# A change to a kernel

A Trainium2 kernel in Tile. Each change is traced through the code before it is run; then its result is given, and at the end why.

## The inputs

From the reference program:

~~~python
D_MODEL = 1024
BATCH = 1
SEQ = 512
DEPTH = 1
CHUNK = 64
Q_BLOCK = 128
GLA_HEADS = 4
GLA_DK = 64
GLA_DV = 128
GLA_LOWRANK = 16
GLA_TAU = 16.0
FOX_HEADS = 8
FOX_HD = 64
D_FF = 2816
CONV_W = 3
EPS = 1e-6
GLA_WIDTH = GLA_HEADS * GLA_DV
FOX_WIDTH = FOX_HEADS * FOX_HD
IN_SPLITS = (GLA_HEADS * GLA_DK, GLA_HEADS * GLA_DK, GLA_WIDTH, GLA_WIDTH, GLA_LOWRANK,
             FOX_WIDTH, FOX_WIDTH, FOX_WIDTH, FOX_HEADS, D_MODEL, D_MODEL)
IN_COLS = sum(IN_SPLITS)
IN_OFFSETS = tuple(int(v) for v in np.cumsum(IN_SPLITS)[:-1])
kernel_name = 'hybrid_gla_fox_convffn_block'
_drawn_inputs = setup_inputs
def setup_inputs(seed: int = 0) -> dict:
    key = jax.random.key(seed)
    ks = jax.random.split(key, 20)
    L = DEPTH
    nrm = jax.random.normal
    return {
        'x': nrm(ks[0], (BATCH, SEQ, D_MODEL), jnp.float32),
        'norm_mix_g': 1.0 + 0.02 * nrm(ks[1], (L, D_MODEL), jnp.float32),
        'w_in': nrm(ks[2], (L, D_MODEL, IN_COLS), jnp.float32) * D_MODEL ** -0.5,
        'gla_alpha_w2': nrm(ks[3], (L, GLA_LOWRANK, GLA_HEADS * GLA_DK), jnp.float32) * GLA_LOWRANK ** -0.5,
        'gla_alpha_b': 0.1 * nrm(ks[4], (L, GLA_HEADS * GLA_DK), jnp.float32),
        'gla_out_norm_g': 1.0 + 0.02 * nrm(ks[5], (L, GLA_WIDTH), jnp.float32),
        'fox_forget_b': 3.0 + nrm(ks[6], (L, FOX_HEADS), jnp.float32),
        'fox_q_norm_g': 1.0 + 0.02 * nrm(ks[7], (L, FOX_HD), jnp.float32),
        'fox_k_norm_g': 1.0 + 0.02 * nrm(ks[8], (L, FOX_HD), jnp.float32),
        'gate_b': 0.1 * nrm(ks[9], (L, 2, D_MODEL), jnp.float32),
        'w_gla_branch': nrm(ks[10], (L, GLA_WIDTH, D_MODEL), jnp.float32) * GLA_WIDTH ** -0.5,
        'w_fox_branch': nrm(ks[11], (L, FOX_WIDTH, D_MODEL), jnp.float32) * FOX_WIDTH ** -0.5,
        'w_out': nrm(ks[12], (L, D_MODEL, D_MODEL), jnp.float32) * D_MODEL ** -0.5,
        'norm_ffn_g': 1.0 + 0.02 * nrm(ks[13], (L, D_MODEL), jnp.float32),
        'w_up': nrm(ks[14], (L, D_MODEL, 2 * D_FF), jnp.float32) * D_MODEL ** -0.5,
        'conv_w': nrm(ks[15], (L, CONV_W, D_FF), jnp.float32) * CONV_W ** -0.5,
        'conv_b': 0.02 * nrm(ks[16], (L, D_FF), jnp.float32),
        'w_down': nrm(ks[17], (L, D_FF, D_MODEL), jnp.float32) * D_FF ** -0.5,
        'norm_final_g': 1.0 + 0.02 * nrm(ks[18], (D_MODEL,), jnp.float32),
    }
def setup_inputs(seed=0):
    import zlib
    import numpy as np
    out = dict(_drawn_inputs(seed))
    spreads = {}
    factors = {'norm_mix_g': 3.38,
     'gla_alpha_b': 3.805,
     'gla_out_norm_g': 8.0,
     'fox_q_norm_g': 8.0,
     'fox_k_norm_g': 8.0,
     'gate_b': 3.737,
     'norm_ffn_g': 11.284,
     'conv_b': 16.702,
     'norm_final_g': 8.444}
    for name, (base, spread) in spreads.items():
        noise = np.random.default_rng([zlib.crc32(name.encode()), seed]).standard_normal(out[name].shape)
        drawn = base * np.exp(spread * noise) if base else spread * noise
        out[name] = __import__('jax').numpy.asarray(drawn.astype(out[name].dtype))
    for name, factor in factors.items():
        out[name] = (out[name] * factor).astype(out[name].dtype)
    return out
~~~

## The kernel

This version passes the check below. Parts that the changes do not touch are left out, as marked.

~~~python
from contextlib import ExitStack
import concourse.bass as bass
import concourse.tile as tile
from concourse import mybir
from concourse._compat import with_exitstack
from concourse.masks import make_identity
F32 = mybir.dt.float32
F32R = mybir.dt.float32r
BF16 = mybir.dt.bfloat16
I32 = mybir.dt.int32
AF = mybir.ActivationFunctionType
ALU = mybir.AluOpType
AX = mybir.AxisListType
PSUM = bass.MemoryType.PSUM
P = 128
T = 512
NT = T // P
D = 1024
KD = D // P
# ... lines 20 to 23 left out
GH, GDK, GDV, GLR = 4, 64, 128, 16
FH, FD = 8, 64
# ... lines 26 to 29 left out
H = T // 2
KB = NF // 2
NPB = (KB + 1) // 2
# ... lines 33 to 42 left out
    (8, "t10", 5, "t11", 2, "v3"),
)
FIRST = (
    ((0, 0), (1, 0), (0, 2), (1, 2), (2, 0), (3, 0), (0, 1), (1, 1), (2, 1), (3, 1), (2, 2), (3, 2)),
# ... lines 47 to 53 stand in the diff
NRAW = 2
NW = 3
NCL = 2
NSS = (NF - NCL) // 2
WIDE = range(1, NSS - 1)
PRELOADED = 2
SUMS_AT = 6
# ... lines 61 to 70 stand in the diff
    return [wp[i] for i in range(wp.shape[0])]
@with_exitstack
def hybrid_kernel(ctx: ExitStack, tc, xT, xt, wp, wu, wd, wf, wn, pp, aw2, fing, out):
    nc = tc.nc
    mm = nc.tensor.matmul
    cpool = ctx.enter_context(tc.tile_pool(name="cpool", bufs=1))
    wpool = ctx.enter_context(tc.tile_pool(name="wpool", bufs=1))
    banks_of = {}
    es_ps = []
    def psum(keep=0, **tags):
        while len(es_ps) > keep:
            es_ps.pop().close()
        for tag, bufs in tags.items():
            es_ps.append(ExitStack())
            banks_of[tag] = es_ps[-1].enter_context(
                tc.tile_pool(name="ps_" + tag, bufs=bufs, space=PSUM, reuse_waits="tile")
# ... lines 87 to 91 left out
    def pax():
        return bank("ax")
# ... lines 94 to 97 left out
    dpool = ctx.enter_context(tc.tile_pool(name="dpool", bufs=1, space=bass.MemoryType.DRAM))
    wsum = [dpool.tile([P, KB * 512], F32, name=f"wsum{i}") for i in range(4)]
    b11, b12, b21, b22 = (wd[i] for i in range(4))
    down_blocks = [b11, wsum[0], wsum[1], b21, wsum[2], b22, wsum[3]]
    copies_at, adds_at = {}, {}
    def parts_at(at, found, todo):
        parts = [(i, b, slice(j * 1024, min((j + 1) * 1024, KB * 512))) for i, b in todo for j in range(NPB)]
# ... lines 105 to 111 stand in the diff
    def pair_recipes(a, b, places, pair):
        at = {}
        for p, r in pair:
            k11, k21, k12, k22 = (wps[i + r] for i in (a, a + 2, b, b + 2))
            new, before, place = {
# ... lines 117 to 119 left out
            at[p, r] = len(recipes)
            recipes.append((new, at[before, r] if before else None, 1024, place))
        return at
    at_qr = pair_recipes(20, 8, ("rawz", "rawp", "raw"), PAIR)
    at_kv = pair_recipes(16, 12, ("rawz", "raw", "rawp"), PAIR2)
    at_out = {}
    n_gate = 24
    n_out = n_gate + 3 * KD - NEARLY
    o11, o21, o12, o22 = (wps[n_out + 2 * i : n_out + 2 * i + 2] for i in range(4))
    rotation = 0
    def fresh(w):
        nonlocal rotation
        recipes.append((w, None, 1024, "raw" if rotation % 4 > 1 else "rawz"))
        rotation += 1
    at_branch = {}
    for i, w in enumerate(wps[n_gate:n_out]):
        fresh(w)
        c = i - (2 * KD - NEARLY)
        if c >= 0:
            at_branch[c] = len(recipes) - 1
            if c in HELD:
                at_out[1, HELD.index(c)] = len(recipes)
                fresh(o11[HELD.index(c)])
# ... lines 143 to 149 stand in the diff
            recipes.append((new[r], at_out[before, r] if before else None, 1024, place))
    recipes += [(w, None, 1024, "raw" if i > 1 else "rawz") for i, w in enumerate(wps[n_out + 8 :])]
    steps = sorted((7 * g + at, g, p) for g in range(NSS) for p, at in SLOT.items())
    steps = [(g, p) for _, g, p in steps]
    NPLAIN = len(recipes)
    at_step = {}
    def place_of(g, b):
        return f"raw{2 * (g % 2) + (b + g // 2) % 2}"
    last_places = ["raw", place_of(NSS, 0), place_of(NSS, 1), "raw", place_of(NSS + 1, 0), place_of(NSS + 1, 1)]
    last_pieces = []
    for b in down_blocks:
        for i in range(NPB):
            m = min(1024, KB * 512 - i * 1024)
            last_pieces.append((b[:, i * 1024 : i * 1024 + m], None, m, last_places[len(last_pieces) % 6]))
    NP = len(recipes) + len(steps) + len(last_pieces)
    at_last = []
    for g, p in steps:
        u11, u12, u21, u22 = (wu[i][:, g * 1024 : (g + 1) * 1024] for i in range(4))
        new, before, place = {
            1: (u11, None, "raw"), 2: (u21, None, "raw"), 3: (u22, None, place_of(g, 1)), 7: (u12, 3, None),
            5: (u12, None, place_of(g, 0)), 6: (u22, 5, None), 4: (u21, 6, None),
        }[p]
        at_step[g, p] = len(recipes)
        recipes.append((new, at_step[g, before] if before else None, 1024, place))
        if g == NSS - 1 and p in EARLY:
            at_last.append(len(recipes))
            recipes.append(last_pieces[len(at_last) - 1])
    for r in last_pieces[len(at_last) :]:
        at_last.append(len(recipes))
        recipes.append(r)
    then = {}
    def behind(n, *what):
        then.setdefault(n, []).append(what)
    for r in range(2):
        behind(KD + 1, "load", at_qr[5, r])
        behind(KD + 3 + r, "sum", at_qr[5, r], at_qr[1, r])
        behind(at_qr[7, r], "load", at_kv[5, r])
        behind(at_qr[2, 1] + r, "sum", at_kv[5, r], at_kv[1, r])
        for at in (at_kv, at_qr):
            for p, q in ((5, 6), (3, 7), (6, 4)):
# ... lines 190 to 197 stand in the diff
        if g + 1 < NSS:
            if g > 0:
                behind(at_step[g, 2], "sum", at_step[g + 1, 5], at_step[g + 1, 1])
            behind(at_step[g, 1], "load", at_step[g + 1, 1])
            behind(at_step[g, 2], "load", at_step[g + 1, 2])
        if g + 2 < NSS:
            behind(at_step[g, 7], "load", at_step[g + 2, 5])
            behind(at_step[g, 4], "load", at_step[g + 2, 3])
    behind(NPLAIN - 2, "load", at_step[0, 1])
    behind(NPLAIN - 1, "load", at_step[0, 2])
# ... lines 208 to 220 stand in the diff
            raws[n] = rawx_pool[0].tile([P, 1024], F32, tag=place, name="rawx")
        for c in (slice(0, WF // 2), slice(WF // 2, WF)) if n == 0 else (slice(0, m),):
# ... lines 223 to 229 stand in the diff
        if n not in raws:
            load_raw(n)
        raw, m = raws[n], recipes[n][2]
        if n in spare:
            hi, lo = spare[n]()
        else:
            hi = wpool.tile([P, 1024], F32R, tag="wh", name="wh", bufs=NW)
            lo = wpool.tile([P, 1024], F32R, tag="wl", name="wl", bufs=NW)
        if n < KD:
            if n > 0:
                copied[:] = [nc.scalar.copy(out=hi[:, :WF], in_=raw)]
                copied.append(nc.vector.tensor_sub(out=lo[:, :WF], in0=raw, in1=hi[:, :WF].bitcast(F32)))
            else:
                a, b = slice(0, WF // 2), slice(WF // 2, WF)
                nc.vector.tensor_copy(out=hi[:, a], in_=raw[:, a])
                first_copy.append(nc.vector.tensor_sub(out=lo[:, a], in0=raw[:, a], in1=hi[:, a].bitcast(F32)))
                after_first.append(lambda: nc.scalar.copy(out=hi[:, b], in_=raw[:, b]))
                after_first.append(lambda: nc.vector.tensor_sub(out=lo[:, b], in0=raw[:, b], in1=hi[:, b].bitcast(F32)))
        else:
            nc.scalar.copy(out=hi[:, :m], in_=raw[:, :m])
            last_split[:] = [nc.vector.tensor_sub(out=lo[:, :m], in0=raw[:, :m], in1=hi[:, :m].bitcast(F32))]
        splits.append((hi, lo))
        for what, i, *other in then.get(n, ()):
            if what == "load":
                load_raw(i)
            elif what == "add":
                raws[i] = raw
                nc.gpsimd.dma_start(raw, recipes[i][0], accum_op=ALU.add)
            else:
                dma_behind(lo, raws[i], recipes[other[0]][0], accum_op=ALU.add)
        for i, b, c in adds_at.get(n, ()):
            dma_behind(lo, wsum[i][:, c], b[:, c], accum_op=ALU.add)
    def dma_behind(lo, out, in_, **k):
        now = nc.gpsimd.tensor_copy(out=tick, in_=lo[:, 0:1].bitcast(F32))
        with tc.issue_after(now.ins):
            return nc.gpsimd.dma_start(out, in_, **k)
    def split_to(n):
        while len(splits) < min(NP, n):
            split_next()
            load_ahead(len(splits))
            for i, b, c in copies_at.get(len(splits) - 1, ()):
                with tc.issue_after(last_load[0].ins):
                    nc.sync.dma_start(wsum[i][:, c], b[:, c])
    def piece(ahead=NW):
        n = taken[0]
        taken[0] += 1
        split_to(n + ahead + sum(i in spare for i in range(n, n + ahead)))
        return splits[n]
    def mm3(ps, ah, al, bh, bl, start, stop, **k):
        mm(ps, lhsT=ah, rhs=bh, start=start, stop=False, **k)
        mm(ps, lhsT=ah, rhs=bl, start=False, stop=False, **k)
        mm(ps, lhsT=al, rhs=bh, start=False, stop=stop, **k)
    def feature_tile(ps, w, xh, xl, w0=0, nk=KD, m=P):
        wh, wl = w
# ... lines 284 to 286 left out
    def token_group(xh, xl, done, n_pieces=4, per=2, n_ax=0):
        banks = []
        last = n_pieces * per - 1
        for i in range(n_pieces):
            wh, wl = piece()
            for tt in range(NT):
                if i == 0:
                    banks.append(pax() if tt < n_ax else pmm())
# ... lines 295 to 302 left out
    def rsqrt_mean(dst, ssq, n, inv, pool, tag):
# ... lines 304 to 312 left out
        for _ in range(3):
            nc.vector.scalar_tensor_tensor(out=w, in0=dst, scalar=-0.5, in1=dst, op0=ALU.mult, op1=ALU.mult)
            nc.vector.tensor_mul(out=w, in0=w, in1=v)
            nc.vector.scalar_tensor_tensor(out=dst, in0=w, scalar=1.5, in1=dst, op0=ALU.add, op1=ALU.mult)
    warm = pax()
# ... lines 318 to 342 left out
    rt = cpool.tile([P, NT], F32, name="rt")
    rb = cpool.tile([P, T], F32, name="rb")
    cpool.tile([P, 80], F32, name="padc")
    def rms_of_sum(s, dst_t, dst_b, pool, tag, between=lambda: None):
        ps = pax()
        for tt in range(NT):
            mm(ps[:, 2 * tt : 2 * tt + 2], lhsT=s[:, tt * P : (tt + 1) * P], rhs=ones, start=True, stop=True)
        rsqrt_mean(dst_t, ps[:, 0 : 2 * NT : 2], NT, 1.0 / D, pool, tag)
        between()
        spread_rms(dst_t, dst_b)
    def spread_rms(dst_t, dst_b):
        ps = pax()
        for tt in range(NT):
# ... lines 356 to 359 left out
        nc.scalar.copy(out=dst_b, in_=ps)
        return last
    work = []
    def fill(n=1 << 30):
        while n > 0 and work:
# ... lines 365 to 367 left out
            except StopIteration:
                work.pop(0)
# ... lines 370 to 373 left out
    xh, xl = (
        [xab[i][:, k * T : (k + 1) * T] for k in range(KD - 2)] + [c[:, i * T : (i + 1) * T] for c in xc]
        for i in range(2)
# ... lines 377 to 383 stand in the diff
    qpool = es_q.enter_context(tc.tile_pool(name="qpool", bufs=1))
    qf = qpool.tile([P, NT, 512], F32, name="qf")
    kf = qpool.tile([P, NT, 512], F32, name="kf")
    vf = qpool.tile([P, NT, 512], F32, name="vf")
    slabs = [t[:, i] for t in (qf, kf) for i in range(NT)]
# ... lines 389 to 392 left out
    gpool = raw_pools["rawp"] = es_g.enter_context(tc.tile_pool(name="gpool", bufs=1))
    rmask = gpool.tile([P, 2 * NC * CH], BF16, name="rmask")
    nc.gpsimd.memset(rmask, 1.0)
    nc.gpsimd.memset(rmask[:, ::CH], 0.0)
    ssum = gpool.tile([P, T], F32, tag="fsq", name="ssum")
# ... lines 398 to 400 left out
    with tc.issue_after(small.ins):
        nc.scalar.activation(out=warm1, in_=nc.const_aps.tensor(1.0, (P, 2), F32), func=AF.Square)
    first = [pmm(), pmm(), pmm(), pmm(), pax()]
    def first_product(k, i):
        wh, wl = splits[k]
# ... lines 406 to 410 left out
    fgs = gpool.tile([P, 2, T], F32, tag="fgs", name="fgs")
    fgt = gpool.tile([P, 2, T], F32, tag="tz", name="fgt")
    parts = [t[:24, i] for t in (fgs, fgt) for i in range(2)][:3]
    fg = parts[0]
    def narrow_products():
        for k in range(KD):
            q = slice(k % NT * WN, (k % NT + 1) * WN)
            mm(first[4][q], lhsT=wns[:, k], rhs=xrs[k], start=(k < NT), stop=(k >= NT))
        for i, part in enumerate(parts):
            nc.scalar.copy(out=part, in_=first[4][(i + 1) * WN : (i + 1) * WN + 24])
# ... lines 421 to 424 left out
    xin = [gpool.tile([P, K2, T], F32, tag=tag, name=tag) for tag in ("x1", "x2")]
    xrs = [xin[k // K2][:, k % K2] for k in range(KD)]
    for k in range(KD):
        nc.sync.dma_start(xrs[k], xT[:, k, :])
        load_raw(k)
        if k == 3:
            nc.sync.dma_start(vf[:, 0, : KD * WN], wn)
    for k in range(KD):
        high = nc.scalar.activation(out=xh[k], in_=xrs[k], func=AF.Copy, scale=col(C_MIX + k))
        split_next()
        with tc.issue_after(first_copy[-1].ins):
# ... lines 436 to 439 left out
        if k == 0:
            with tc.issue_after(high.ins):
                second = after_first[0]()
            with tc.issue_after(low.ins):
                first_copy.append(after_first[1]())
            with tc.issue_after(second.ins):
                nc.scalar.activation(out=ssum, in_=xrs[k], func=AF.Square)
        else:
            sq = gpool.tile([P, T], F32, tag="sq", name="sq", bufs=2)
# ... lines 449 to 472 left out
    nc.scalar.copy(out=aw2s[0:24], in_=aw2t)
    nc.scalar.copy(out=aw2s[64:88], in_=aw2t)
# ... lines 475 to 485 left out
    early = dpool.tile([P, NEARLY, T], F32, name="early")
# ... lines 487 to 490 left out
    rms_of_sum(ssum, rt, rb, cpool, "r1", between=lambda: last_first(range(4)))
    nc.vector.tensor_mul(out=fg, in0=fg, in1=rb[:24])
    nc.scalar.copy(out=gls[0:24], in_=fg)
    nc.scalar.copy(out=gls[32:56], in_=fg)
    nc.vector.tensor_sub(out=gls[64:88], in0=fg, in1=gls[0:24].bitcast(F32))
    kg = gpool.tile([P, 2, T], F32, tag="kg", name="kg")
    qg = gpool.tile([P, 2, T], F32, tag="qg", name="qg")
    for ps, dst in zip(first, (kg[:, 0, :], kg[:, 1, :], qg[:, 0, :], qg[:, 1, :])):
        nc.vector.tensor_mul(out=dst, in0=ps, in1=rb)
    fill(4)
    tz = gpool.tile([P, 2, T], F32, tag="tz", name="tz")
    mz = gpool.tile([P, 2, T], F32, tag="mz", name="mz")
    ft8, fm8 = (gpool.tile([P, T], F32, tag=tag, name=tag) for tag in ("ft", "fm"))
    ft, fm = ft8[:FH], fm8[:FH]
    for j in range(2):
        pz = pax()
# ... lines 507 to 529 left out
    def load_cb(h, qb):
# ... lines 531 to 533 left out
        with tc.issue_after(last_k.ins):
            nc.gpsimd.tensor_add(out=cb[:, n - P :], in0=cb[:, n - P :], in1=negm)
    e1 = gpool.tile([P, 2, T], F32, name="e1")
    e2 = gpool.tile([P, 2, T], F32, tag="e2", name="e2")
    dec = gpool.tile([P, 2 * NC], F32, name="dec")
# ... lines 539 to 549 left out
    last_k = nc.gpsimd.tensor_mul(out=e2, in0=kg, in1=e2)
    ke = e2
    nc.vector.scalar_tensor_tensor(out=e1, in0=qg, scalar=GDK ** -0.5, in1=e1, op0=ALU.mult, op1=ALU.mult)
    qe = e1
# ... lines 554 to 560 stand in the diff
        )
    def qk_norm(dst, ssq, tts):
        n = len(tts) * FH
        rq = gpool.tile([P, NT * FH], F32, tag="rq", name="rq", bufs=2)[:, :n]
        rsqrt_mean(rq, ssq[:, tts[0] : tts[-1] + 1].rearrange("p a b -> p (a b)"), n, 1.0 / FD, gpool, f"rq{n}")
        for i, tt in enumerate(tts):
            d3 = dst[:, tt, :].rearrange("p (h d) -> p h d", d=FD)
            nc.vector.tensor_mul(
                out=d3, in0=d3, in1=rq[:, i * FH : (i + 1) * FH].unsqueeze(2).broadcast_to([P, FH, FD])
            )
    def gate_tile(put):
        ps = pmm()
        wh, wl = piece()
        for k in range(KD):
            c = slice(k * P, (k + 1) * P)
            mm3(ps, wh[:, c], wl[:, c], xh[k], xl[k], k == 0, k == KD - 1)
            yield
        put(ps)
# ... lines 579 to 585 stand in the diff
        with tc.issue_after(last_v[0].ins):
            nc.scalar.activation(out=xrs[k], in_=xrs[k], func=AF.Copy, scale=col(C_MIX + k))
    h11, h12, h21, h22 = (xin[j][:, :, i * H : (i + 1) * H] for i in range(2) for j in range(2))
    sources = {5: h22, 7: h21, 6: h11, 3: h12}
    pair_ops = {}
    def pair_sums(u, after):
        with tc.issue_after(after.ins):
# ... lines 593 to 601 left out
    def pair_split(p, after, tag, tag_low=None):
        hi = gpool.tile([P, K2, H], F32R, tag=tag, name="h" + tag)
        if tag_low is not None:
            lo = gpool.tile([P, K2, H], F32R, tag=tag_low, name="l" + tag_low)
        else:
            if not lows_left:
                lows = gpool.tile([P, K2, T], F32R, tag="x2", name="lx2")
                lows_left.extend(lows[:, :, i * H : (i + 1) * H] for i in range(2))
            lo = lows_left.pop()
        nc.scalar.copy(out=hi, in_=sources[p])
        with tc.issue_after(after.ins):
            nc.vector.tensor_sub(out=lo, in0=sources[p], in1=hi.bitcast(F32))
        pair_ops[p] = (hi, lo)
    def pair_operand(p, k, t):
        if p in pair_ops:
            return (a[:, k, t] for a in pair_ops[p])
        i, j = {1: (0, 0), 2: (0, 1), 4: (1, 1)}[p]
        t = slice(i * H + t.start, i * H + t.stop)
        return xh[j * K2 + k][:, t], xl[j * K2 + k][:, t]
# ... lines 621 to 626 stand in the diff
            for t2 in range(2):
                if r == 0 and p == 6:
                    banks.setdefault(name, []).append(pmm())
# ... lines 630 to 638 left out
                if r == 1:
                    pair_done(p, t2, ps, ssq, left, right(), final)
                yield
    def pair_done(p, t2, ps, ssq, left, right, final):
        def scaled(out, tt):
            nc.scalar.activation(out=out, in_=ps, func=AF.Copy, scale=rt[:, tt : tt + 1])
        def minus(tt):
            nc.vector.scalar_tensor_tensor(
# ... lines 647 to 653 stand in the diff
        elif p == 1:
            nc.scalar.copy(out=right[:, 2 + t2], in_=ps)
        elif p == 3:
            scaled(left[:, t2], t2)
        elif p == 6:
            nc.vector.tensor_add(out=ps, in0=ps, in1=right[:, 2 + t2])
            minus(t2)
        elif p == 2:
            scaled(right[:, t2], t2)
            final(t2)
        elif p == 7:
            minus(2 + t2)
        else:
            scaled(right[:, 2 + t2], 2 + t2)
            final(2 + t2)
    def silu(tt):
# ... lines 670 to 676 stand in the diff
            load_cb(h, qb)
    late = {}
    qssq, kssq = (gpool.tile([P, NT, FH], F32, name=f"{c}ssq") for c in "qk")
    work += [gate_tile(put_early(i)) for i in range(NEARLY)] + [
        pair_stage(PAIR, qssq, qf, lambda: late["gz"], silu)
    ]
    fill(8)
    gpool.tile([P, 40], F32, name="padg")
    kdt = gpool.tile([P, NT, 2, P], F32, name="kdt")
    for j in range(2):
        pt = pax()
        for tt in range(NT):
            nc.tensor.transpose(pt[:, tt * P : (tt + 1) * P], kd[:, j, tt * P : (tt + 1) * P], ident)
        nc.scalar.copy(out=kdt[:, :, j, :], in_=pt.rearrange("p (t c) -> p t c", c=P))
    prev = gpool.tile([P, 2, NC, GDV], F32, tag="prev", name="prev")
    with tc.issue_after(ready.ins):
        nc.gpsimd.memset(prev[:, :, 0, :], 0.0)
    scs = []
    for i in range(4):
        tag = ("ft", "fm", "sc2", "sc3")[i]
        sc = gpool.tile([P, 4, P], F32, tag=tag, name=tag)
        with tc.issue_after(ready.ins):
            nc.gpsimd.memset(sc, 0.0)
        scs.append(sc)
    gmi = gmask.bitcast(I32).unsqueeze(1).broadcast_to([P, 4, P])
    fill(4)
    psc = [pax() for _ in range(4)]
    for tt in range(NT):
# ... lines 705 to 711 left out
    for sc, ps in zip(scs, psc):
# ... lines 713 to 716 left out
    pkv = [pax() for _ in range(NT)]
# ... lines 718 to 720 left out
    for tt in range(NT):
# ... lines 722 to 731 left out
    for tt in range(NT):
        fill(4 if tt < NT - 1 else 2)
# ... lines 734 to 744 left out
    def transpose_heads(u):
        for par in range(2):
            pt = pax()
# ... lines 748 to 753 left out
            for j in range(2):
                h = 2 * j + par
                nc.scalar.activation(
                    out=ogr[h][:, 2 * u * P : 2 * (u + 1) * P].rearrange("p (t l) -> p t l", l=P),
                    in_=pt.rearrange("p (t j l) -> p t j l", j=2, l=P)[:, :, j, :], func=AF.Copy, scale=col(C_OG + h),
                )
    gssq = gpool.tile([P, 2, 2, 2, 2], F32, name="gssq")
    obs = [[pax(), pax()] for _ in range(2)]
# ... lines 762 to 771 left out
    late["gz"] = gpool.tile([P, NT, 512], F32, tag="vg", name="gz")
    for u in range(2):
        for t2, j, c in quarters:
# ... lines 775 to 782 left out
    for u in range(2):
        for par in range(2):
            for t2, j, c in quarters:
                junk = gpool.tile([P, GDV], F32, tag="gjunk", name="gjunk", bufs=2)
# ... lines 787 to 790 left out
    rg = gpool.tile([P, 16], F32, name="rg")
    rsqrt_mean(rg, gssq.rearrange("p u a b c -> p (u a b c)"), 16, 1.0 / GDV, gpool, "rg")
    ons = late["ons"] = gpool.tile([P, NT, 512], F32, tag="prev", name="ons")
# ... lines 794 to 802 left out
    work += [pair_stage(PAIR2, kssq, kf, lambda: vf)]
    for u in range(2):
        fill(HEADS_AT[u])
# ... lines 806 to 808 left out
    es_f = ExitStack()
    opool = es_z.enter_context(tc.tile_pool(name="opool", bufs=1, side="right", reuse_waits="tile"))
    oth, otl = ([opool.tile([P, T], F32R, tag="ot", name=f"ot{c}{i}", bufs=2 * GH) for i in range(GH)] for c in "hl")
# ... lines 812 to 825 stand in the diff
        pk = bank("lg")
        for tt in range(NT):
            nc.tensor.transpose(pk[:, tt * P : (tt + 1) * P], kf[:, tt, pair * P : (pair + 1) * P], ident)
        kh, kl = (fpool.tile([P, T], F32R, tag=tag, name=tag, bufs=2) for tag in ("kh", "kl"))
        nc.scalar.copy(out=kh, in_=pk)
        nc.vector.tensor_sub(out=kl, in0=pk, in1=kh.bitcast(F32))
        qk[pair] = [kh, kl]
    def prepare_q(pair):
        pq = bank("lg")
        for tt in range(NT):
            nc.tensor.transpose(pq[:, tt * P : (tt + 1) * P], qf[:, tt, pair * P : (pair + 1) * P], ident)
# ... lines 837 to 842 left out
    def prepare_v(h):
        hd = slice(h * FD, (h + 1) * FD)
        v2 = vs[h] = fpool.tile([P, NT, 2, FD], F32R, tag="v2", name="v2", bufs=2)
        nc.scalar.copy(out=v2[:, :, 0, :], in_=vf[:, :, hd])
# ... lines 847 to 849 left out
    def logits(pair, qbs):
# ... lines 851 to 853 left out
        for qb in qbs:
            n = (qb + 1) * P
            q = slice(qb * P, n)
            for j, (a, b) in enumerate(((qh, kh), (ql, kh), (qh, kl))):
                for lg, r in zip(lgs, rows):
                    last = mm(lg[:, place_of_q(qb)], lhsT=a[r, q], rhs=b[r, :n], start=(j == 0), stop=(j == 2))
        for i, lg in enumerate(lgs):
            h = 2 * pair + i
            pr = probs[h, qbs] = fpool.tile([P, T], F32, tag="pr", name="pr", bufs=4)
            for qb in qbs:
                p = pr[:, place_of_q(qb)]
                nm = fpool.tile([P, 8], F32, tag="nm", name="nm", bufs=8)[:, :1]
                nc.vector.tensor_tensor_reduce(
                    out=p, in0=lg[:, place_of_q(qb)], in1=cbs.pop((h, qb)), scale=-1.0, scalar=3e38,
# ... lines 868 to 880 left out
    def transposed(h, qbs):
        pr = probs.pop((h, qbs))
# ... lines 883 to 885 left out
        for i, (kb, qb) in enumerate(parts):
# ... lines 887 to 896 left out
    def values(h):
# ... lines 898 to 904 left out
        for kb in range(NT):
            w = v2[:, kb, :, :].rearrange("p a d -> p (a d)")
            for j, t in enumerate(pts[h]):
                mm(
                    po[:, kb * P :], lhsT=w, rhs=columns(t, kb), start=(kb == j == 0), stop=(kb == NT - 1 and j == 1),
                    skip_group_check=True,
                )
        pts.pop(h)
# ... lines 913 to 917 left out
        nc.scalar.copy(out=ol, in_=po[other])
# ... lines 919 to 921 left out
    def split_values(pair):
        o = oo[pair][0]
        nc.scalar.copy(out=oth[pair], in_=o)
        nc.vector.tensor_sub(out=otl[pair], in0=o, in1=oth[pair].bitcast(F32))
    units = [(pair, qbs) for pair in range(FH // 2) for qbs in QBS]
    work += gates
# ... lines 928 to 933 left out
    for i, run in enumerate(RUNS):
        for unit in units[2 * i : 2 * i + 2]:
            last = logits(*unit)
        for what in run:
            if isinstance(what, int):
                with tc.issue_after(last.ins):
# ... lines 940 to 945 left out
            elif what[0] == "t":
# ... lines 947 to 956 left out
    x2pool = ctx.enter_context(tc.tile_pool(name="x2pool", bufs=1, reuse_waits="tile"))
    held_place = x2pool.tile([P, 2 * KB * H], F32R, tag="act2", name="held")
    for r in range(2):
        spare[at_out[1, r]] = lambda r=r: tuple(
            held_place[:, (2 * r + i) * 1024 : (2 * r + i + 1) * 1024] for i in range(2)
        )
    x2d = dpool.tile([P, NT, D], F32, name="x2d")
    es_b = ExitStack()
# ... lines 965 to 970 stand in the diff
    o1, o7, o3, o65, o24 = operand(1), operand(7), operand(3), operand(65, T), operand(24, T, "h")
    o24.append([])
    oops = {1: (o1, 0), 7: (o7, 0), 3: (o3, 0), 6: (o65, 0), 5: (o65, H), 2: (o24, 0), 4: (o24, H)}
    def halve(o, k, src):
        nc.scalar.copy(out=o[0][k], in_=src)
        nc.vector.tensor_sub(out=o[1][k], in0=src, in1=o[0][k].bitcast(F32))
    def minus_sum(out, a, b):
        nc.vector.scalar_tensor_tensor(out=out, in0=a, scalar=-1.0, in1=b, op0=ALU.mult, op1=ALU.subtract)
# ... lines 979 to 1032 stand in the diff
    xs = x2pool.tile([P, 2 * KB * H], F32, tag="act2", name="xs")[:, : KD * T].rearrange("p (k t) -> p k t", t=T)
    x2h, x2l = xh, xl
    ssq = cpool.tile([P, NT, 2], F32, name="ssq")
    def out_product(p, accs, rs=(0, 1), first=True):
# ... lines 1037 to 1048 left out
    def finish_block(i, j, accs, op):
        for t2 in range(2):
            x = x2[2 * i + t2][j]
            op(out=x, in0=x, in1=accs[t2])
            junk = bpool.tile([P, T], F32, tag="zd", name="junk", bufs=NEARLY)
            nc.scalar.activation(out=junk, in_=x, func=AF.Square, accum_out=ssq[:, 2 * i + t2, j : j + 1])
            nc.scalar.dma_start(x2d[:, 2 * i + t2, j * T : (j + 1) * T], x)
    def x2_halves(ks, t):
        for k in ks:
            nc.scalar.copy(out=x2h[k][:, t], in_=xs[:, k, t])
            nc.vector.tensor_sub(out=x2l[k][:, t], in0=xs[:, k, t], in1=x2h[k][:, t].bitcast(F32))
    def transpose_half(i):
        t = slice(i * H, (i + 1) * H)
        for k in range(0, KD // 2, 2):
            pt = pax()
# ... lines 1064 to 1069 left out
            for a in range(2):
                nc.scalar.activation(
                    out=xs[:, k + a, t], in_=pt[:, a * H : (a + 1) * H], func=AF.Copy, scale=col(C_FFN + k + a)
                )
            x2k = [x[:, : 4 * T].rearrange("p (k t) -> p k t", t=T)[:, k : k + 2, t] for x in xab]
            nc.scalar.copy(out=x2k[0], in_=xs[:, k : k + 2, t])
            nc.vector.tensor_sub(out=x2k[1], in0=xs[:, k : k + 2, t], in1=x2k[0].bitcast(F32))
    later_banks = []
    def transpose_later(i):
        for k in range(KD // 2, KD):
            if i == 0:
                later_banks.append(pax())
# ... lines 1082 to 1085 left out
            if i == 1:
                nc.scalar.activation(out=xs[:, k], in_=pt, func=AF.Copy, scale=col(C_FFN + k))
                nc.scalar.copy(out=x2h[k], in_=xs[:, k])
                nc.vector.tensor_sub(out=x2l[k], in0=xs[:, k], in1=x2h[k].bitcast(F32))
    def minus(i, j, accs):
        for t2 in range(2):
            x = x2[2 * i + t2][j]
            nc.vector.tensor_sub(out=x, in0=x, in1=accs[t2])
    accy = [pmm(), pmm()]
# ... lines 1095 to 1101 stand in the diff
    for t2 in range(2):
        nc.vector.tensor_add(out=x2[t2][0], in0=x2[t2][0], in1=ox[t2])
    minus(1, 1, accz)
    accx = [pax(), pax()]
# ... lines 1106 to 1120 left out
    def plain_products(banks, ws, ks, k0=0, k1=KD - 1):
        for k in ks:
            c = slice(k * P, (k + 1) * P)
            for ps, (wh, wl) in zip(banks, ws):
                mm3(ps, wh[:, c], wl[:, c], x2h[k], x2l[k], k == k0, k == k1)
    plain_banks = [(pmm(), pmm()) for _ in range(NCL)]
    plain.append(plain_banks.pop())
# ... lines 1128 to 1135 left out
    rawx_pool.append(npool)
    for g in range(2):
        for p in (5, 3):
            load_raw(at_step[g, p])
    for g in range(2):
        n = at_step[g, 5]
        nc.gpsimd.dma_start(raws[n], recipes[at_step[g, 1]][0], accum_op=ALU.add)
    s2 = cpool.tile([P, NT], F32, name="ssq2")
    nc.vector.tensor_reduce(out=s2, in_=ssq, axis=AX.X, op=ALU.add)
    rsqrt_mean(rt, s2, NT, 1.0 / D, cpool, "r1")
    with tc.issue_after(spread_rms(rt, rb).ins):
# ... lines 1147 to 1149 left out
    xo = npool.tile([P, 6 * KH * H], F32R, tag="xo", name="xo")
    places2 = [t[:, i * 2048 : (i + 1) * 2048] for t in (xo, xw) for i in range(3)]
    both = {p: x.rearrange("p (k a t) -> p k a t", a=2, t=H) for p, x in zip((1, 5, 3, 2, 6, 7), places2)}
    xops = {p: (x[:, :, 0], x[:, :, 1]) for p, x in both.items()}
    xops[4] = tuple(x.rearrange("p (k t) -> p k t", t=H) for x in xc)
    x11, x12, x21, x22 = (xs[:, j * KH : (j + 1) * KH, i * H : (i + 1) * H] for i in range(2) for j in range(2))
    def split_x(p, src, after=None):
        with tc.issue_after(after[0].ins) if after else ExitStack():
            hi = nc.scalar.copy(out=xops[p][0], in_=src)
        with tc.issue_after(after[1].ins) if after else ExitStack():
            lo = nc.vector.tensor_sub(out=xops[p][1], in0=src, in1=xops[p][0].bitcast(F32))
        return hi, lo
    def block(name, n=1, pool=npool):
        return pool.tile([P, n, KB, H], F32, tag=name, name=name)
# ... lines 1164 to 1193 left out
        nc.scalar.copy(out=ops[i][0][:, k], in_=src[:, k])
# ... lines 1195 to 1241 left out
        wh, wl = piece()
# ... lines 1243 to 1251 left out
        wh, wl = piece()
# ... lines 1253 to 1260 left out
    def joint(g, ps, out=None, tag="joint3"):
        if out is None or g in WIDE:
# ... lines 1263 to 1272 left out
    def down(ps, p, piece_no, ws, t2, c0=0, n=512, first=True):
        t = slice(t2 * P, (t2 + 1) * P)
        wh, wl = ws
# ... lines 1276 to 1291 left out
        for t2 in range(2):
# ... lines 1293 to 1313 left out
        ps = st[name]
# ... lines 1315 to 1325 left out
        elif p in (3, 5):
# ... lines 1327 to 1360 left out
    def place():
# ... lines 1362 to 1366 left out
    def residual(ps, tt, c0, n, end=False, op=nc.vector.tensor_add):
# ... lines 1368 to 1378 left out
        if tt in sums:
# ... lines 1380 to 1408 left out
    def store(tt, ps=None):
# ... lines 1410 to 1419 left out
    def add(ps, t2, i, j, op=nc.vector.tensor_sub, c=slice(0, 512)):
# ... lines 1421 to 1430 left out
    left = range(len(EARLY), NPB)
    for i in left:
        first_down(i)
        w = -(-KB // len(left))
        split_act(1, operands[1], slice((i - left[0]) * w, min((i - left[0] + 1) * w, KB)))
    for t2 in range(2):
# ... lines 1437 to 1439 left out
    for t2 in range(2):
        add(acc2[t2], t2, 1, 1)
    product(2, acc1, first=False)
    for t2 in range(2):
# ... lines 1444 to 1447 left out
    for t2 in range(2):
        residual(acc3[t2], t2, 0, 512)
    product(4, acc1, first=False)
    for t2 in range(2):
        residual(acc1[t2], 2 + t2, 512, 512, op=nc.vector.tensor_sub)
    product(5, acc2, first=False)
    for t2 in range(2):
# ... lines 1455 to 1457 left out
    ends = slice(H, T)
    nc.vector.tensor_add(out=end[:, ends], in0=x2t[:, 3, ends], in1=acc1[1][:, ends])
    groups = [[(acc1[0], 0, 512)], [(acc1[1], 0, H), (end, H, H)]]
    for i in range(NPB - NTAIL):
        ws = piece()
        for t2 in range(2):
# ... lines 1464 to 1466 left out
    for t2 in range(2):
        for ps, c0, n in groups[t2]:
            for i, ws in enumerate(last):
                down(ps, 6, NPB - NTAIL + i, ws, t2, c0, n, first=False)
            if ps is not end:
                residual(ps[:, c0 : c0 + n], 2 + t2, c0, n, end=(t2 == 1))
        store(2 + t2, end[:, ends] if t2 == 1 else None)
OFF = dict(gq=0, gk=256, gv=512, gr=1024, glr=1536, fq=1552, fk=2064, fv=2576, ff=3088, gg=3096, gf=4120)
def _layout(inputs):
# ... lines 1476 to 1483 left out
        return w_in[:, OFF[name] : OFF[name] + n]
    ps = []
    gg, gf = ([by_feature(cols(name, D), c) for c in range(KD)] for name in ("gg", "gf"))
# ... lines 1487 to 1495 stand in the diff
    for j in range(2):
        ps += [by_token(a["w_out"][0][:, j * 512 : (j + 1) * 512], i) for i in range(4)]
    for f in range(NCL):
# ... lines 1499 to 1536 left out
def kernel(**inputs):
# ... lines 1538 to 1542 left out
    for name, v in _layout(inputs).items():
        v = np.ascontiguousarray(v)
        arrays[f"in_{name}_dram"] = v
        args.append(
# ... lines 1547 to 1553 left out
~~~

## The check

Each version is built for the chip and then run in the instruction-level simulator with its race detector on. The run must end, and the outputs must be finite and agree with the reference within bounds. A version can fail by a data race, a semaphore race, a deadlock, NaN or inf, wrong values, a read of memory that it has not written, or a refusal by the build. The simulator fills memory that was never written with NaN and refuses most reads of bytes that still belong to an earlier tile. Tile gives a tile its slot at its first write; tiles of one tag take their slots in the order in which the code first writes them, while other ready work may be reordered; a deadlock over slots is found when the kernel is built.

## Change 1, to the kernel above

~~~diff
--- before.py
+++ after.py
@@ -47,7 +47,10 @@
     tuple((i, j) for j in range(3) for i in range(4)),
 )
 NEARLY = 4
-HEADS_AT = (2, 6)
+ORDER = (0, 4, 1, 5, 2, 6, 3, 7)
+GG = ORDER[KD - NEARLY :] + ORDER[: KD - NEARLY]
+HEADS_AT = (6, 8)
+NORM_AT = (5, 1)
 NWARM = 10
 WF = 4 * P
 WN = 32
@@ -61,10 +64,11 @@
 SLOT = {1: -1, 5: 0, 2: 2, 3: 4, 6: 5, 7: 8, 4: 10}
 EARLY = (6, 7)
 COPY_AT = [8 + i * 2 // 3 for i in range(18)] + [20 + i // 2 for i in range(6)]
-ADD_AT = [44 + i * 2 // 3 for i in range(18)] + [56 + i * 3 // 2 for i in range(6)]
+ADD_AT = list(range(42, 56)) + [58, 60, 80, 81]
+LAST_ADD_AT = [2 + 3 * i for i in range(6)]
 OUT = (1, 5, 2, 3, 6, 7, 4)
 HELD = (3, 4)
-OSUM = (5, 6)
+OSUM = (3, 4)
 PAIR = ((5, 0), (5, 1), (1, 0), (1, 1), (3, 0), (3, 1), (6, 0), (6, 1), (2, 0), (7, 0), (7, 1), (2, 1), (4, 0), (4, 1))
 PAIR2 = PAIR[2:4] + PAIR[:2] + PAIR[4:]
 def wp_pieces(wp):
@@ -105,7 +109,7 @@
         for n, part in zip(at, parts):
             found.setdefault(n, []).append(part)
     parts_at(COPY_AT, copies_at, ((0, b12), (2, b22), (1, b22), (3, b21)))
-    parts_at(ADD_AT, adds_at, ((0, b11), (2, b12), (1, wsum[0]), (3, wsum[1])))
+    parts_at(ADD_AT, adds_at, ((0, b11), (1, wsum[0]), (2, b12)))
     recipes = [(wf[n], None, WF, None) for n in range(KD)]
     wps = wp_pieces(wp)
     recipes += [(w, None, 1024, "raw" if i < 2 else "rawz") for i, w in enumerate(wps[:8])]
@@ -143,7 +147,7 @@
     for p in OUT[1:]:
         for r in range(2):
             new, before, place = {
-                2: (o21, None, "raw"), 3: (o22, None, "rawz"), 7: (o12, 3, None), 5: (o12, None, "zr"),
+                2: (o21, None, "raw"), 3: (o22, None, "rawz"), 7: (o12, 3, None), 5: (o12, None, "five"),
                 6: (o22, 5, None), 4: (o21, 6, None),
             }[p]
             at_out[p, r] = len(recipes)
@@ -190,8 +194,7 @@
                 behind(at[p, r], "add", at[q, r])
         for p, q in ((5, 6), (3, 7), (6, 4)):
             behind(at_out[p, r], "add", at_out[q, r])
-        behind(at_branch[OSUM[0] + r], "load", at_out[5, r])
-        behind(at_branch[OSUM[1] + r], "sum", at_out[5, r], at_out[1, r])
+        behind(at_branch[OSUM[r]], "sum", at_out[5, r], at_out[1, r])
     for g in range(NSS):
         for p, q in ((5, 6), (3, 7), (6, 4)):
             behind(at_step[g, p], "add", at_step[g, q])
@@ -208,13 +211,16 @@
     freed = [at_step[NSS - g, p] for g, p in ((1, 1), (2, 7), (2, 4), (1, 2), (1, 7), (1, 4))] + at_last
     for n, i in zip(freed, at_last):
         behind(n, "load", i)
+    parts_at([at_last[i] for i in LAST_ADD_AT], adds_at, ((3, wsum[1]),))
     raws, splits, taken, first_copy, after_first, copied, last_load = {}, [], [0], [], [], [], []
     spare, last_split = {}, []
-    rawx_pool, raw_pools = [], {"raw": wpool}
+    rawx_pool, raw_pools, fives = [], {"raw": wpool}, []
     def load_raw(n):
         new, _, m, place = recipes[n]
         if n < KD:
             raws[n] = slabs[n]
+        elif place == "five":
+            raws[n] = fives.pop(0)
         elif place in raw_pools:
             raws[n] = raw_pools[place].tile([P, 1024], F32, tag=place, name=place, bufs=NRAW)
         else:
@@ -223,7 +229,7 @@
             last_load[:] = [nc.sync.dma_start(raws[n][:, c], new[:, c])]
     def load_ahead(n):
         for i in range(n, min(NPLAIN, n + 2 * NRAW)):
-            if i not in raws and recipes[i][1] is None:
+            if i not in raws and recipes[i][1] is None and recipes[i][3] != "five":
                 load_raw(i)
     def split_next():
         n = len(splits)
@@ -377,7 +383,8 @@
     )
     es_z = ExitStack()
     zpool = es_z.enter_context(tc.tile_pool(name="zpool", bufs=1, side="right"))
-    ogr = [zpool.tile([P, T], F32, tag="og", name=f"ogr{h}", bufs=GH) for h in range(GH)]
+    ogr2 = [zpool.tile([P, 2 * T], F32, tag="og", name=f"ogr{i}", bufs=2) for i in range(2)]
+    ogr = [ogr2[h // 2][:, h % 2 * T : (h % 2 + 1) * T] for h in range(GH)]
     zpool.tile([P, 120], F32, name="padz")
     raw_pools["rawz"] = es_z.enter_context(tc.tile_pool(name="rawz", bufs=1, side="right"))
     es_q = ExitStack()
@@ -554,7 +561,10 @@
     nrt = gpool.tile([P, NT], F32, name="nrt")
     nc.vector.tensor_scalar_mul(out=nrt, in0=rt, scalar1=-1.0)
     def squares(dst, ssq, tt):
-        sq = gpool.tile([P, 512], F32, tag="fsq", name="fsq", bufs=1)
+        if dst is kf:
+            sq = gpool.tile([P, 512], F32, tag="sq", name="ksq", bufs=2)
+        else:
+            sq = gpool.tile([P, 512], F32, tag="fsq", name="fsq", bufs=1)
         nc.scalar.activation(out=sq, in_=dst[:, tt, :], func=AF.Square)
         nc.vector.tensor_reduce(
             out=ssq[:, tt, :], in_=sq.rearrange("p (h d) -> p h d", d=FD), axis=AX.X, op=ALU.add
@@ -579,7 +589,7 @@
     def put_early(i):
         def put(ps):
             z = gpool.tile([P, T], F32, tag="sq", name="early", bufs=2)
-            nc.scalar.copy(out=z, in_=ps)
+            nc.vector.tensor_mul(out=z, in0=ps, in1=rb)
             nc.sync.dma_start(early[:, i], z)
         return put
     for k in range(KD):
@@ -621,6 +631,9 @@
     def pair_stage(pair, ssq, left, right, final=lambda tt: None):
         banks = {name: [pmm() for _ in range(2)] for name in "zx"}
         for p, r in pair:
+            if left is kf and (p, r) == NORM_AT:
+                with tc.issue_after(last_split[0].ins):
+                    qk_norm(qf, qssq, range(NT))
             name = {5: "z", 3: "z", 1: "x", 2: "x", 6: "y", 7: "y", 4: "y"}[p]
             new = p in (5, 1, 6)
             wh, wl = piece()
@@ -647,7 +660,7 @@
                 out=left[:, tt], in0=ps, scalar=nrt[:, tt : tt + 1], in1=left[:, tt], op0=ALU.mult, op1=ALU.subtract
             )
             squares(left, ssq, tt)
-            if t2 == 1:
+            if t2 == 1 and left is kf:
                 qk_norm(left, ssq, range(tt - 1, tt + 1))
         if p == 5:
             scaled(left[:, 2 + t2], 2 + t2)
@@ -670,7 +683,7 @@
         gz, ons = late["gz"], late["ons"]
         sg = gpool.tile([P, 512], F32, tag="sq", name="sg", bufs=2)
         nc.scalar.activation(out=sg, in_=gz[:, tt], func=AF.Sigmoid)
-        nc.gpsimd.tensor_mul(out=sg, in0=gz[:, tt], in1=sg)
+        nc.vector.tensor_mul(out=sg, in0=gz[:, tt], in1=sg)
         nc.vector.tensor_mul(out=ons[:, tt], in0=ons[:, tt], in1=sg)
     for qb in range(NT):
         for h in range(2):
@@ -812,14 +825,13 @@
     fpool = es_f.enter_context(tc.tile_pool(name="fpool", bufs=1, reuse_waits="tile"))
     gtpool = es_z.enter_context(tc.tile_pool(name="gtpool", bufs=1, side="right", reuse_waits="tile"))
     zrs = [gtpool.tile([P, 2 * T], F32, tag="zr", name="zr", bufs=2) for _ in range(GH // 2)]
-    raw_pools["zr"] = gtpool
     zs = [gtpool.tile([P, T], F32, tag="zg", name=f"zg{i}", bufs=KD) for i in range(KD)]
-    zg = {NEARLY + i: zs[i] for i in range(4)}
-    zf = {i: zrs[i // 2][:, i % 2 * T : (i % 2 + 1) * T] for i in range(4)}
-    zf.update({4 + i: zs[4 + i] for i in range(4)})
+    zg = dict(zip(GG[NEARLY:], zs))
+    zf = {c: zrs[i // 2][:, i % 2 * T : (i % 2 + 1) * T] for i, c in enumerate(ORDER[:4])}
+    zf.update(zip(ORDER[4:], zs[4:]))
     def put_in(z):
         return lambda ps: nc.vector.tensor_mul(out=z, in0=ps, in1=rb)
-    gates = [gate_tile(put_in(z)) for z in [zg[c] for c in range(NEARLY, KD)] + [zf[c] for c in range(KD)]]
+    gates = [gate_tile(put_in(z)) for z in [zg[c] for c in GG[NEARLY:]] + [zf[c] for c in ORDER]]
     psum(mm=2, lg=4, pt=2)
     qk, vs = {}, {}
     def prepare_k(pair):
@@ -965,6 +977,8 @@
     bpool = es_b.enter_context(tc.tile_pool(name="bpool", bufs=1, reuse_waits="tile"))
     ogh = [bpool.tile([P, T], F32R, name=f"ogh{i}") for i in range(GH)]
     ogl = []
+    fives.append(bpool.tile([P, 1024], F32, name="five"))
+    load_raw(at_out[5, 0])
     def operand(n, m=H, halves="hl"):
         ts = [bpool.tile([P, KD // 2, m], F32R, name=f"o{c}{n}") for c in halves]
         return [[t[:, k] for k in range(KD // 2)] for t in ts]
@@ -979,54 +993,59 @@
     def sigmoid(z, out, **k):
         with tc.issue_after(last_copy[0].ins):
             return nc.scalar.activation(out=out, in_=z, func=AF.Sigmoid, **k)
-    for i in range(NEARLY):
-        zg[i] = bpool.tile([P, T], F32, tag="zd", name="zd", bufs=NEARLY)
-        nc.sync.dma_start(zg[i], early[:, i])
-        nc.vector.tensor_mul(out=zg[i], in0=zg[i], in1=rb)
     for h in range(GH):
         nc.scalar.copy(out=ogh[h], in_=ogr[h])
+        if h == 2:
+            fives.append(zpool.tile([P, 2 * T], F32, tag="og", name="five", bufs=2))
+            load_raw(at_out[5, 1])
         ogl.append(
-            zpool.tile([P, T], F32R, tag="og", name=f"ogl{h}", bufs=GH) if h else held_place[:, 4 * 1024 : 4 * 1024 + T]
+            held_place[:, 4 * 1024 + h * T : 4 * 1024 + (h + 1) * T]
+            if h < GH - 1
+            else zpool.tile([P, 2 * T], F32R, tag="og", name=f"ogl{h}", bufs=2)[:, :T]
         )
         nc.vector.tensor_sub(out=ogl[h], in0=ogr[h], in1=ogh[h].bitcast(F32))
     held = []
+    def add_branches(c, eng):
+        out = zg[c] if c < KD // 2 else zf[c]
+        eng.tensor_add(out=out, in0=zf[c], in1=zg[c])
     def merge(c):
-        z = zf[c]
+        s = pax()[:, :H]
         if c < KD // 2:
             y = zg[c]
-            nc.gpsimd.tensor_add(out=y, in0=z, in1=y)
             halve(o1, c, y[:, :H])
-            s = bpool.tile([P, T], F32, tag="sg", name="s", bufs=2)[:, :H]
             nc.vector.tensor_sub(out=s, in0=y[:, :H], in1=y[:, H:])
             halve(o7, c, s)
         else:
             k = c - KD // 2
-            nc.gpsimd.tensor_add(out=z, in0=z, in1=zg[c])
-            y = zg[k]
+            z, y = zf[c], zg[k]
             nc.vector.tensor_sub(out=y[:, H:], in0=z[:, H:], in1=y[:, H:])
             minus_sum(y[:, :H], y[:, H:], y[:, :H])
             halve(o65, k, y)
-            s = bpool.tile([P, T], F32, tag="sg", name="s", bufs=2)[:, :H]
             minus_sum(s, z[:, :H], y[:, :H])
             halve(o3, k, s)
             o24[1].append(gtpool.tile([P, T], F32R, tag="zg", name=f"ol{c}", bufs=KD))
             halve(o24, k, z)
-    for c in range(KD):
+    for i, c in enumerate(ORDER):
         w = piece()
         pg = pmm()
         feature_tile(pg, w, ogh, ogl, nk=GH)
         pf = pmm()
         feature_tile(pf, w, oth, otl, w0=GH, nk=GH)
+        if i == 0:
+            for j, n in enumerate(GG[:NEARLY]):
+                zg[n] = bpool.tile([P, T], F32, tag="zd", name="zd", bufs=NEARLY)
+                nc.sync.dma_start(zg[n], early[:, j])
         z = zf[c]
         sigmoid(zg[c], zg[c], bias=col(C_GB + c))
         last_sigmoid = sigmoid(z, z, bias=col(C_GB + KD + c))
+        if i > 0:
+            merge(ORDER[i - 1])
         nc.vector.tensor_mul(out=zg[c], in0=pg, in1=zg[c])
         nc.vector.tensor_mul(out=z, in0=pf, in1=z)
-        if c > 0:
-            merge(c - 1)
-        if c in HELD:
+        add_branches(c, nc.gpsimd if i < KD - 1 else nc.vector)
+        if i in HELD:
             held.append(piece())
-    merge(KD - 1)
+    merge(ORDER[-1])
     x2 = [[opool.tile([P, T], F32, tag="ot", name="x2t", bufs=2 * GH) for _ in range(2)] for _ in range(NT)]
     for tt, j in ((2, 1), (3, 1), (0, 0), (1, 0), (2, 0), (3, 0), (0, 1), (1, 1)):
         nc.scalar.dma_start(x2[tt][j], xt[tt * P : (tt + 1) * P, j * T : (j + 1) * T])
@@ -1095,7 +1114,7 @@
     out_product(1, accy)
     ox = []
     for t2 in range(2):
-        ox.append(bpool.tile([P, T], F32, tag="sg", name="ox", bufs=2))
+        ox.append(bpool.tile([P, T], F32, tag="zd", name="ox", bufs=NEARLY))
         nc.scalar.copy(out=ox[t2], in_=accy[t2])
     accz = [pmm(), pmm()]
     out_product(5, accz)
@@ -1487,9 +1506,9 @@
     for name in ("gv", "fq", "fk", "fv", "gr"):
         ps += [by_token(cols(name, 512), i) for i in range(4)]
         if name == "gv":
-            ps += gg[:NEARLY]
-    ps += gg[NEARLY:] + gf
-    for c in range(KD):
+            ps += [gg[c] for c in GG[:NEARLY]]
+    ps += [gg[c] for c in GG[NEARLY:]] + [gf[c] for c in ORDER]
+    for c in ORDER:
         ps.append(
             np.concatenate([by_feature(a["w_gla_branch"][0], c), by_feature(a["w_fox_branch"][0], c)], axis=1)
         )
~~~

### Trace

1. The hunks, in order.
- Constants: `ORDER`, `GG` = (2,6,3,7,0,4,1,5), `HEADS_AT` (6,8), `NORM_AT` (5,1).
- `ADD_AT` has 18 entries, `LAST_ADD_AT` 6, `OSUM` (3,4).
- `parts_at(ADD_AT...)`: three sums; wsum[3] leaves.
- Output recipe 5: place "five".
- The "load" of `at_out[5, r]` goes; the "sum" sits behind `at_branch[OSUM[r]]`.
- wsum[3] += wsum[1] is keyed on `at_last`; `fives` and two branches are added.
- `ogr` becomes halves of two [P, 1024] tiles, tag "og", bufs 2.
- `squares` for kf uses tag "sq".
- `put_early` multiplies by `rb`.
- `qk_norm(qf)` moves into the kf stage.
- `silu` moves to VectorE.
- `zg`, `zf` and `gates` are re-indexed.
- `five` in bpool, loaded at once.
- The ogl places, the second `five`, `add_branches`, `s` in PSUM, the branch loop.
- `ox` moves to tag "zd".
- `_layout` follows GG and ORDER.

2. DRAM sums. The old `ADD_AT` has 24 = 4·NPB entries, so NPB = 6 and KB = 11. The new list has 14 + 4 = 18 = 3·6 entries: wsum[0] at 42–47, wsum[1] at 48–53, wsum[2] at 54, 55, 58, 60, 80, 81. wsum[1] += wsum[0] part j comes six splits after part j of wsum[0], on tracked dpool tiles.

3. Are 80 and 81 early enough? Recipes: 8 + 8 + 14 + 14 = 44; `at_qr` is 16–29 and `at_kv` 30–43. Gates occupy 44–55. Branch 0..3 are 56..59, `at_out[1,0]` = 60, branch 4 = 61, `at_out[1,1]` = 62, branches 5–7 = 63–65, output pieces 66–77 with `at_out[5,r]` = 66, 67. Splits 80 and 81 fall around the start of the steps, long before wsum[2] is read at last pieces 24–29.

4. wsum[3] is `down_blocks[6]`, last pieces 36–41. Part j is added at split `at_last[2+3j]` = 2, 5, ..., 17. `freed` is six step splits followed by `at_last`, so the load of `at_last[36]` is behind `at_last[30]`. The add at 17 precedes it in code. The source wsum[1] is final from split 53.

5. Do the `raws` exist when the "sum" runs? `split_to(n + ahead + sum(i in spare ...))` with `ahead=NW`=3: taking piece 55 splits through 57, and taking branch 0 (n = 56) splits through 58. Sum 0 fires in split 59, sum 1 in split 61. Split 59 comes with `piece()` at i = 1 (n = 57, target 60); split 61 at i = 2 (n = 58, 60 in spare, target 62). Both `load_raw(at_out[5, r])` calls stand before the branch loop. `load_ahead` skips "five", and `if n not in raws` skips the reload at 66 and 67, so `fives.pop(0)` runs exactly twice, each after an append.

6. Tag "og", two slots: ogr2[0], ogr2[1], `five`, `ogl3`. `five` is written at h = 2 and needs ogr2[0]'s slot, whose last readers are the copies and subs at h = 0, 1, already issued. `ogl3` is a fourth tile. Is a slot free for it? Slot A holds `five`, slot B holds ogr2[1]. The first write of `ogl3` is `nc.vector.tensor_sub(out=ogl[h], in0=ogr[h], in1=ogh[h]...)` at h = 3, and `ogr[3]` = `ogr2[1][:, T:2T]`. That instruction reads ogr2[1], so slot B cannot be released before it completes.

7. Could `ogl3` take slot A instead? Tiles of one tag are first written in code order, so the second `five` takes slot A first. It is `raws[67]`, released only after split 67, the accumulate "add" of `at_out[6,1]`, its split, and `at_out[4,1]` = split 77. Split 67 needs a "wh" slot (bufs 3) released by the branch matmuls. Those are `feature_tile(pg, w, ogh, ogl, nk=GH)`, which read `ogl[3]` at every c. Even the sum at split 61 waits on `lo` through `dma_behind`: split 61 needs the slot of split 57, since 60 is spare, and that slot is read by branch 1's matmuls over `ogl[3]`.

8. A test against the old arithmetic. There were four slots with ogr0..3; `ogl0` lay in `held_place`, and `ogl{h}` took the slot of ogr[h−1], freed by the previous sub, so no tile waited on its own source. In the new code the order of allocation at h: `fives.append` at `h == 2`, `ogl3` at h = 3. With `bufs=2`, three tiles must be live at that sub: ogr2[1] as source, `ogl3` as destination, `five` as loaded weights. The count is 3 against 2. The cycle: the sub waits for a slot; slot B waits for the sub; slot A waits for splits 61 and 67, which wait for matmuls, which wait for the sub. This is a slot deadlock, present on every schedule.

9. Does any printed line break the cycle? The "og" tag is explicit on all four tiles, all come from `zpool`, and all carry `bufs=2`. `h < GH - 1` sends h = 0, 1, 2 to `held_place` and h = 3 to the tag. If the second `five` were placed after `ogl3`, it would use slot B, but the code writes it first at `h == 2`. The cycle stands.

10. Earlier refusals? `held_place` has 2·11·256 = 5632 columns; the ogl views end at 4096 + 3·512 = 5632, exactly in range. `s = pax()[:, :H]` is written in fp32 by VectorE from SBUF inputs. `halve` reads it with one PSUM input per instruction, as the Trainium skill's page PSUM — Partial Sum Buffer requires. `put_early` has one PSUM input too. `add_branches` on GpSimd touches SBUF only. Bpool gains 4 KiB for `five` and loses the 4 KiB of "sg". The bank count of "ax" in the branch phase is set in lines left out.

11. Tag "zd", four slots: zg[2], zg[6], zg[3], zg[7], released in merges 6 and 7, before `ox` takes two. The `junk` tiles rotate in the other two slots.

12. Tag "zg", eight slots: `ol4` is allocated in merge(4) at i = 2. zs[1] = zg[4] was last read by `add_branches(4)` and zs[0] = zg[0] within merge(4), so slots are free. For `ol5`, the slot of zg[5] is free the same way; `ol6` and `ol7` use slots of zg[0] and zg[1].

13. Indexing. `early[:, j]` holds gate GG[j], scaled once by `rb`, and `zg[n]` reads it by `enumerate(GG[:NEARLY])`. merge(k+4) follows merge(k) in ORDER, and `o24[1]` is appended in k order. `qk_norm(qf)` at the fourth entry of PAIR2 needs `qssq` complete; the qf stage precedes in `work`, and `squares` covers tt 0–3 at p = 6 and 7. What `HEADS_AT` gates lies in lines left out.

14. Weighing. The one fault found is the slot cycle on tag "og" in steps 6–9, certain and found when the kernel is built. No earlier refusal shows in the printed lines. The forecast is a deadlock reported by the build.

Verdict before the run: it deadlocks (chance of passing: 6 in 100).

### Result

The version deadlocked.

~~~text
DeadlockException: Deadlock detected!
Tile wh_2978 (needed by I-2980, InstTensorCopy from kernel.py::255) is waiting for a slot of tag 'wh' (without tag= or offset=, a tile's tag is its name) of pool 'wpool' (bufs=3); all of that tag's slots are held by wh_2771, wh_2855, wh_2931.
Tile ogl3_2929 (needed by I-2930, InstTensorTensor from kernel.py::1006) is waiting for a slot of tag 'og' of pool 'zpool' (bufs=2); all of that tag's slots are held by five_2925, ogr1_116.
Tile rawz_3035 (needed by I-3036, InstDMACopy from kernel.py::229) is waiting for a slot of tag 'rawz' (without tag= or offset=, a tile's tag is its name) of pool 'rawz' (bufs=2); all of that tag's slots are held by rawz_2859, rawz_3027.
Tile x2t_3322 (needed by I-3325, InstDMACopy from kernel.py::1051) is waiting for a slot of tag 'ot' of pool 'opool' (bufs=8); all of that tag's slots are held by oth0_1671, oth1_1672, oth2_1673, oth3_1674, otl0_1675, otl1_1676, otl2_1677, otl3_1678.
Tile raw_3126 (needed by I-3127, InstDMACopy from kernel.py::229) is waiting for a slot of tag 'raw' (without tag= or offset=, a tile's tag is its name) of pool 'wpool' (bufs=2); all of that tag's slots are held by raw_2683, raw_2984.
If the tiles on a line above must be live at the same time, raise bufs= for their tag or give some of them another tag.
  line 1569, in kernel: with tile.TileContext(nc) as tc:
~~~

## Trying a fix

Steps 6 to 9 found this fault. In the message, `ogl3_2929`, needed by I-2930 at line 1006, lacks an "og" slot because `five_2925` and `ogr1_116` hold both. The repair lets `ogl3` inherit `ogr2[0]`'s slot and allocates the second `five` after the loop.

~~~diff
--- before.py
+++ after.py
@@ -996,7 +996,4 @@
     for h in range(GH):
         nc.scalar.copy(out=ogh[h], in_=ogr[h])
-        if h == 2:
-            fives.append(zpool.tile([P, 2 * T], F32, tag="og", name="five", bufs=2))
-            load_raw(at_out[5, 1])
         ogl.append(
             held_place[:, 4 * 1024 + h * T : 4 * 1024 + (h + 1) * T]
@@ -1005,4 +1002,6 @@
         )
         nc.vector.tensor_sub(out=ogl[h], in0=ogr[h], in1=ogh[h].bitcast(F32))
+    fives.append(zpool.tile([P, 2 * T], F32, tag="og", name="five", bufs=2))
+    load_raw(at_out[5, 1])
     held = []
     def add_branches(c, eng):
~~~

`ogl3` now follows the h = 0 and 1 readers of `ogr2[0]`, and `five` follows the h = 3 subtraction, the last reader of `ogr2[1]`. No write waits on its own source. The load still stands before the branch loop, so split 61 finds `raws[67]`. No space is added. The remaining risk is a hidden fault in the "ax" bank count or the left-out lines; passing is likely. Chance of passing: 77 in 100.

The patched version passed the check.

The run confirms that both tiles get slots in the new order; the patched version was not run on a chip. The patch cures the fault in the kernel's own order of first writes and keeps the change's aims. The load into the second `five` now waits for the h = 2 and h = 3 readers of `ogr2[1]`.

## Why change 1 failed

The rule is the check's own: a tile gets its slot at its first write, and tiles of one tag are first written in code order. An instruction that reads one tile of a tag and first writes another needs both slots at once. Before the change, four "og" slots held `ogr0..3` and `ogl0` lay in `held_place`, so each later `ogl{h}` found an earlier `ogr` slot freed. The cycle lies in the code, not in the checker.

On a chip. The build stops while the instructions are being ordered, so no program exists and nothing reaches a chip.

The trace in hindsight. Steps 6 to 8 decided it. The patched version bears out step 9's remark that a second `five` placed after `ogl3` would use slot B. So step 8's "three tiles must be live at that sub" holds only for the order that the change wrote.

Step 7 holds: 60 is spare, so 57, 58 and 59 fill the three 'wh' slots and 61 takes that of 57. Step 11 is false in "released in merges 6 and 7" for two of its four tiles: zg[6] and zg[7] are last read by `add_branches(6)` and `add_branches(7)`, and only zg[2] and zg[3] are last read in those merges. Its last sentence goes beyond the printed code: `junk` shares the tag "zd", and no printed line keeps it out of the slots of `ox` after their last use. Step 12 goes beyond the code in "`ol6` and `ol7` use slots of zg[0] and zg[1]": zf[2] has the tag "zg" too and is last read by `add_branches(2)`, before merge(6), so the code does not settle which free slots they take. That slots are free is right.

Step 3's "around the start of the steps" rested on left-out lines, since the number of pieces after split 77 is not printed; steps 10 and 13 left the "ax" count and `HEADS_AT` open. The patched version keeps both and passes in the simulator.

To carry over. When a change lowers `bufs` of a tag, adds a tile to it, moves a first write or keeps a tile live for longer, list that tag's tiles in order of first write and count those live at each first write. An instruction whose source and destination are two tiles of the tag needs two slots at once, so a tile that is first written before it and freed only after it can close a cycle.
